# A change to a kernel

A Trainium2 kernel in raw Bass. Each change is traced through the code before it is run; then its result is given, and at the end why.

## The inputs

From the reference program:

~~~python
D_MODEL = 1024
BATCH = 1
SEQ = 1024
DEPTH = 2
CTX_LEN = 256
GRID_W = 64
Q_BLOCK = 128
ROPE_BASE = 10000.0
EPS = 1e-6
GQA_HEADS = 8
GQA_KV_HEADS = 2
GQA_HEAD_DIM = 64
MLA_HEADS = 8
MLA_Q_RANK = 256
MLA_KV_RANK = 128
MLA_NOPE_DIM = 64
MLA_ROPE_DIM = 32
MLA_V_DIM = 64
ATTN_WIDTH = GQA_HEADS * GQA_HEAD_DIM + MLA_HEADS * MLA_V_DIM
ATTN_SPLITS = (GQA_HEADS * GQA_HEAD_DIM, GQA_KV_HEADS * GQA_HEAD_DIM, GQA_KV_HEADS * GQA_HEAD_DIM,
               MLA_Q_RANK, MLA_KV_RANK, MLA_ROPE_DIM, ATTN_WIDTH)
ATTN_IN = (GQA_HEADS + 2 * GQA_KV_HEADS) * GQA_HEAD_DIM + MLA_Q_RANK + MLA_KV_RANK + MLA_ROPE_DIM + ATTN_WIDTH
HY_WIDTH = D_MODEL
HY_ORDER = 2
HY_SHORT = 3
HY_BANDS = 16
HY_EMB = 1 + 2 * HY_BANDS
HY_FFN = 64
HY_FAST_DECAY = 0.3
HY_SLOW_DECAY = 1.5
HY_DECAY_TARGET = 1e-2
CONV_CH = D_MODEL // 2
CONV_WIDTH = 31
SB_HEADS = 8
SB_HEAD_DIM = 64
SB_WIDTH = SB_HEADS * SB_HEAD_DIM
EV_IN = 2 * CONV_CH + 3 * SB_WIDTH
EV_OUT_IN = CONV_CH + SB_WIDTH
def setup_inputs(seed=0):
    out = dict(first_inputs(seed))
    for name, value in second_inputs(seed + 1).items():
        if name != "x":
            out[name + "_2"] = value
    return out
def setup_inputs(seed=0):
    import zlib
    import numpy as np
    out = dict(_drawn_inputs(seed))
    spreads = {}
    factors = {'attn_q_norm': 5.718,
     'attn_k_norm': 7.489,
     'mla_q_norm': 6.615,
     'hy_conv_b': 17.534,
     'hy_freq': 4.135,
     'ev_dw_b_2': 3.386,
     'ev_ln_b_2': 4.556,
     'ev_q_g_2': 3.668,
     'ev_k_g_2': 5.114,
     'od_rg_b_2': 25.375,
     'od_ig_b_2': 8.0,
     'hy_ffn_b2': 3.209}
    for name, (base, spread) in spreads.items():
        noise = np.random.default_rng([zlib.crc32(name.encode()), seed]).standard_normal(out[name].shape)
        drawn = base * np.exp(spread * noise) if base else spread * noise
        out[name] = __import__('jax').numpy.asarray(drawn.astype(out[name].dtype))
    for name, factor in factors.items():
        out[name] = (out[name] * factor).astype(out[name].dtype)
    return out
~~~

## The kernel

This version passes the check below. Parts that the changes do not touch are left out, as marked.

~~~python
from contextlib import ExitStack
import math
import numpy as np
import concourse.bass as bass
from concourse import mybir
F32 = mybir.dt.float32
I32 = mybir.dt.int32
ALU = mybir.AluOpType
ACT = mybir.ActivationFunctionType
AX = mybir.AxisListType
P = 128
D = 1024
KT = D // P
L = 1024
TT = L // P
NC = 512
CTX = 256
EPS = 1e-6
GQ, GKV, HD = 8, 2, 64
# ... lines 20 to 27 left out
C_GATE = C_PE + ROPE
# ... lines 29 to 31 left out
def row(v, n):
    return v.partition_broadcast(n)
# ... lines 34 to 36 left out
def signals(n):
    return n + START
def tools(nc, ctx, tag):
    used, fresh = [], []
    def sb(name, shape, dt=F32):
        return ctx.enter_context(nc.sbuf_tensor(f"{tag}_{name}", shape, dt))
    def pb(name, shape, dt=F32):
        return ctx.enter_context(nc.psum_tensor(f"{tag}_{name}", shape, dt))
    def sem(name, software=False):
        if software:
            fresh.append(nc.alloc_semaphore(f"{tag}_{name}"))
            return fresh[-1]
        used.append(ctx.enter_context(nc.semaphore(f"{tag}_{name}")))
        return used[-1]
# ... lines 51 to 75 left out
    def __init__(self, eng, sem, start=0):
        self.eng, self.sem, self.start, self.n = eng, sem, start, 0
# ... lines 78 to 83 left out
        sb, pb, sem, begin = tools(nc, ctx, "const")
# ... lines 85 to 94 left out
EXPERTS = GROUPS * PER_GROUP
MODS_AT_ONCE = P // 32
HY_FFN, HY_BANDS = 64, 16
# ... lines 98 to 100 left out
        sb, _, sem, _ = tools(nc, ctx, "proj_early")
# ... lines 102 to 110 left out
        sb, _, sem, _ = tools(nc, ctx, "query_early")
# ... lines 112 to 120 left out
def load_projection(sp, d, early):
# ... lines 122 to 128 left out
    wv = d["attn_w_in"][0].rearrange("(kt p) n -> p kt n", p=P)
# ... lines 130 to 132 left out
def load_queries(sp, d, early):
# ... lines 134 to 137 left out
    wv = d["attn_w_in"][0].rearrange("(kt p) n -> p kt n", p=P)
    for c, (a, b) in enumerate(Q_CHUNKS):
        to = early.w_q[:, :, :] if c == 0 else early.w_gate[:, :, a - C_GATE:b - C_GATE]
# ... lines 141 to 147 left out
def stage_modulations(nc, d, svec, early):
    Q = MODS_AT_ONCE
# ... lines 150 to 154 left out
    with ExitStack() as ctx:
        sb, pb, sem, begin = tools(nc, ctx, "mod")
        weights = sb("weights", [P, KT, Q * NC])
        bias, rows = sb("bias", [P, NC]), sb("rows", [P, NC])
# ... lines 159 to 161 left out
        cols = sb("cols", [HY_FFN, 3])
# ... lines 163 to 245 left out
def modulate_group(nc, acc, svec, weights, kts=range(KT)):
    width = weights.shape[2] // MODS_AT_ONCE
    for kt in kts:
        for j in range(MODS_AT_ONCE):
            mm = nc.tensor.matmul(acc[32 * j:32 * (j + 1), :], svec[:, kt, :], weights[:, kt, j * width:(j + 1) * width],
                                  start=(kt == 0), stop=(kt == KT - 1))
    return mm
def attention_project(nc, tag, d, ident, src, n_tiles, key0, vec, with_queries, early, queries):
    S = 2
# ... lines 255 to 270 left out
    with ExitStack() as ctx:
        sb, pb, sem, begin = tools(nc, ctx, tag)
# ... lines 273 to 276 left out
        cols, gain = sb("cols", [P, 3, KT]), sb("gain", [P, KT])
# ... lines 278 to 332 left out
        with nc.Block() as block:
# ... lines 334 to 413 left out
            def _(act):
# ... lines 415 to 418 left out
                def modulate(n, s):
                    act.wait_ge(turned, signals((n * S + s) * 2 + 1))
                    for kt in range(4):
                        last = nc.scalar.activation(hT[:, s, kt, :], turn[:, 0, kt, :], ACT.Identity,
                                                    bias=cols[:, 0, kt:kt + 1], scale=gain[:, kt:kt + 1])
                    last.then_inc(hT_act, 1)
# ... lines 425 to 485 left out
            def _(dve):
# ... lines 487 to 509 left out
                def modulate(n, s):
                    dve.wait_ge(turned, signals((n * S + s) * 2 + 2))
                    for kt in range(4, KT):
                        last = nc.vector.tensor_scalar(hT[:, s, kt, :], turn[:, 1, kt - 4, :], gain[:, kt:kt + 1],
                                                       cols[:, 0, kt:kt + 1], ALU.mult, ALU.add)
                    last.then_inc(hT_dve, 1)
# ... lines 516 to 681 left out
def stage_attention(nc, d, ident, ahead, rooms, svec):
# ... lines 683 to 700 left out
    with ExitStack() as ctx:
        sb, pb, sem, begin = tools(nc, ctx, "att")
# ... lines 703 to 705 left out
        total, both, inv = sb("total", [P, PAIR, NCH]), sb("both", [P, SET]), sb("inv", [P, SET])
# ... lines 707 to 723 left out
        weighted, oT_low, oT_high, backed, added, inverted, o_done = (
# ... lines 725 to 728 left out
        with nc.Block() as block:
# ... lines 730 to 765 left out
            def _(pool):
                def body(n, i, seg):
                    for s in range(2):
                        pool.wait_ge(o_done, signals(n * SETS + (s + 1) * (SETS // 2)))
                        cols = bass.ds(i * (2 * HD) + (seg[0] + s) * HD, HD)
# ... lines 771 to 789 left out
            def _(act):
# ... lines 791 to 814 left out
                def store_mod(m):
                    layer, at = mod_columns(m)
                    act.wait_ge(mod_summed, signals(m + 1))
                    for q in range(MODS_AT_ONCE):
                        to = layer * 3 * D + at + q * P
                        act.dma_start(d["mods"][:, to:to + P], mod_rows[32 * q:32 * q + 3, :]).then_inc(mod_stored, 16)
# ... lines 821 to 841 left out
                act.wait_ge(mod_stored, signals(16 * MODS_AT_ONCE * LATE_MODS))
            @block.vector
            def _(dve):
# ... lines 845 to 861 left out
                def invert(n, k):
                    dve.wait_ge(added, signals(n * SETS + (k + 1)))
                    dve.wait_ge(o_done, signals(n * SETS + k))
                    nc.vector.reciprocal(inv[:, :], both[:, :]).then_inc(inverted, 1)
                def normalise(n, k):
# ... lines 867 to 871 left out
                    nc.vector.tensor_tensor(o[:, s, k % 2 * SET:(k % 2 + 1) * SET, :],
                                            acc[:, BACK_AT:BACK_AT + SET * HD].rearrange("p (t e) -> p t e", e=HD),
                                            inv[:, :].unsqueeze(2).to_broadcast([P, SET, HD]), ALU.mult).then_inc(o_done, 1)
                def add_mod(m):
                    dve.wait_ge(mod_bias_in, signals(16 * MODS_AT_ONCE * (m + 1)))
                    dve.wait_ge(mod_made, signals(m + 1))
                    dve.wait_ge(mod_stored, signals(16 * MODS_AT_ONCE * m))
                    nc.vector.tensor_tensor(mod_rows[:, :], acc[:, MOD_AT:MOD_AT + P], mod_bias[:, :], ALU.add).then_inc(mod_summed, 1)
# ... lines 880 to 912 left out
            def _(pe):
                def score(n, j, c, here, following):
# ... lines 915 to 917 left out
                    cols = slice(t * P, (t + 1) * P)
# ... lines 919 to 926 left out
                    nc.tensor.matmul(scores(j, c), qT[e, s, cols], kT[e, s, CHUNKS[c]], start=True, stop=True).then_inc(scored[c], 1)
                def weigh(n, k, lump):
                    s = k // 2
                    if lump == 0:
# ... lines 931 to 933 left out
                        if not (isinstance(n, int) and n == 0 and k == 0):
                            pe.wait_ge(o_done, signals(n * SETS + k))
# ... lines 936 to 953 left out
                def modulate(m):
                    pe.wait_ge(mod_in, signals(16 * (m + 1)))
                    modulate_group(nc, acc[:, MOD_AT:MOD_AT + P], svec, mod_w[:, :, :]).then_inc(mod_made, 1)
# ... lines 957 to 997 left out
def three_parts(eng, n_tiles, front, ahead, middle, back, after, prepare=None):
# ... lines 999 to 1030 left out
    for kt in range(KT):
# ... lines 1032 to 1042 left out
def load_out_weights(sp, w, weights, w_in, c):
    cols = slice(c * NC, (c + 1) * NC)
    sp.dma_start(weights[:, :, cols], w.rearrange("(kt p) n -> p kt n", p=P)[:, :, cols]).then_inc(w_in[c], 16)
def weights_ahead(nc, ctx, tag, w):
    sb, _, sem, _ = tools(nc, ctx, f"{tag}_early")
# ... lines 1048 to 1052 left out
def project_out(nc, tag, ident, src, gate, w, gain, resid, dst, final_w=None, norm=None, route=None, early=None, ahead=None):
    S = 2
    planes = len(src.shape) == 3
    with ExitStack() as ctx:
        sb, pb, sem, begin = tools(nc, ctx, tag)
# ... lines 1058 to 1064 left out
        if norm is not None:
            shift, scale, norm_w, hT = norm
            xn = sb("xn", [P, S, D])
            cols, h_gain = sb("cols", [P, 3, KT]), sb("h_gain", [P, KT])
# ... lines 1069 to 1094 left out
        with nc.Block() as block:
            @block.sync
            def _(sp):
# ... lines 1098 to 1125 left out
                sp.dma_start(gain_row[:, :], row(gain, P)).then_inc(rows_in, 16)
                if final_w is not None:
                    sp.dma_start(final_row[:, :], row(final_w, P)).then_inc(rows_in, 16)
# ... lines 1129 to 1171 left out
            def _(act):
# ... lines 1173 to 1189 left out
                def write_out(n, s):
                    act.wait_ge(h_turned, signals(n * S + (s + 1)))
                    act.wait_ge(gain_ready, signals(1))
                    for kt in range(H_ACT):
                        last = nc.scalar.activation(hT[:, kt, rows_of(n, s)], h_turn[:, s % H, kt, :], ACT.Identity,
                                                    bias=cols[:, 0, kt:kt + 1], scale=h_gain[:, kt:kt + 1])
# ... lines 1196 to 1198 left out
                else:
                    for n, v in enumerate((shift, scale, norm_w)):
                        act.dma_start(cols[:, n, :], columns(v), allow_slow_non_contiguous=True).then_inc(cols_in, 16)
# ... lines 1202 to 1208 left out
            def _(dve):
                dve.sem_inc(summed, S)
                dve.sem_inc(scaled, 2)
# ... lines 1212 to 1242 left out
                def write_out(n, s):
                    dve.wait_ge(h_turned, signals(n * S + (s + 1)))
                    for kt in range(H_ACT, KT):
                        last = nc.vector.tensor_scalar(hT[:, kt, rows_of(n, s)], h_turn[:, s % H, kt, :], h_gain[:, kt:kt + 1],
                                                       cols[:, 0, kt:kt + 1], ALU.mult, ALU.add)
# ... lines 1248 to 1250 left out
                def prepare():
# ... lines 1252 to 1258 left out
                    nc.vector.scalar_tensor_tensor(h_gain[:, :], cols[:, 1, :], 1.0, cols[:, 2, :], ALU.add,
# ... lines 1260 to 1277 left out
            def _(pe):
                pe.sem_inc(product, 2 * S)
                pe.sem_inc(turned, 2 * S)
# ... lines 1281 to 1332 left out
HY_PARTS = 3
# ... lines 1334 to 1340 left out
def stage_hyena_project(nc, d, ident, hT, svec, early, conv):
    CH_TILES = D // P
# ... lines 1343 to 1345 left out
    PAIRS = HY_PARTS * CH_TILES // 2
# ... lines 1347 to 1352 left out
    def made(r, name):
        return signals(PER * r + (ORDER if r else FIRST_ORDER).index(name) + 1)
# ... lines 1355 to 1357 left out
    with ExitStack() as ctx:
        sb, pb, sem, begin = tools(nc, ctx, "hyp")
# ... lines 1360 to 1365 left out
        kept = sb("kept", [P, NC])
        sums = sb("sums", [P, 3, NC])
# ... lines 1368 to 1374 stand in the diff
        m_acc = pb("m_acc", [P, NC])
        m_in = sem("m_in", software=True)
        m_bias_in, m_stored, m_product, m_summed = (sem(n) for n in ("m_bias_in", "m_stored", "m_product", "m_summed"))
# ... lines 1378 to 1383 left out
        wv = d["hy_w_in"][0].rearrange("(kt p) n -> p kt n", p=P)
# ... lines 1385 to 1390 left out
        upper, lower = slice(0, KH), slice(KH, KT)
        early_l, late_l = slice(0, NC), slice(NC, L)
        begin(conv.sems)
        with nc.Block() as block:
            @block.sync
            def _(sp):
                def load(n):
                    i, s = n // 2 + 1, n % 2
                    sp.wait_ge(product, signals(PER * (2 * n + 2)))
                    sp.dma_start(weights[:, s, :, :], wv[:, :, i * D + s * NC:i * D + (s + 1) * NC]).then_inc(w_in[s], 16)
# ... lines 1401 to 1408 left out
                def bias(g):
                    layer, c = divmod(g, 6 * D // NC)
                    if g:
                        sp.wait_ge(m_summed, signals(g))
                    for j in range(Q):
                        cols = slice(c * NC + j * P, c * NC + (j + 1) * P)
                        sp.dma_start(m_bias[32 * j:32 * (j + 1), :], row(d["mod_b_2"][layer, cols], 32)).then_inc(m_bias_in, 16)
                def store_mod(g):
                    sp.wait_ge(m_summed, signals(g + 1))
                    for j in range(Q):
                        to = 6 * D + g * NC + j * P
                        sp.dma_start(d["mods"][:, to:to + P], m_rows[32 * j:32 * j + 3, :]).then_inc(m_stored, 16)
                bias(0)
                load_filter(sp, d, conv)
                for r in range(PAIRS):
# ... lines 1424 to 1433 stand in the diff
                store(PAIRS - 1, 1)
                for t in range(TT):
# ... lines 1436 to 1438 left out
                sp.wait_ge(m_stored, signals(16 * Q * MODS))
# ... lines 1440 to 1443 left out
            def _(pool):
# ... lines 1445 to 1447 left out
                for g in range(MODS):
                    layer, c = divmod(g, 6 * D // NC)
                    pool.wait_ge(m_product, signals(g))
                    wv2 = d["mod_w_2"][layer].rearrange("(p kt) n -> p kt n", kt=KT)
                    pool.dma_start(m_weights[:, :, :], wv2[:, :, c * NC:(c + 1) * NC]).then_inc(m_in, 16)
                pool.wait_ge(m_in, 16 * MODS)
            @block.scalar
            def _(act):
# ... lines 1456 to 1460 left out
                def centre(r, e):
# ... lines 1462 to 1465 left out
                    nc.scalar.activation(u[:, e, :], whole[:, e, :], ACT.Identity, bias=taps[:, TAPS, m:m + 1],
# ... lines 1467 to 1474 left out
                for r in range(PAIRS):
# ... lines 1476 to 1481 left out
                empty(PAIRS - 1, 0)
                empty(PAIRS - 1, 1)
# ... lines 1484 to 1490 left out
            def _(dve):
                def right_sum(to, a, b, op):
                    nc.vector.tensor_tensor(right[:, to, :, :], a, b, op).then_inc(right_made, 1)
                    dve.wait_ge(right_made, signals(to + 1))
# ... lines 1495 to 1529 left out
                def modulation(g):
                    dve.wait_ge(m_product, signals(g + 1))
                    dve.wait_ge(m_bias_in, signals(16 * Q * (g + 1)))
                    if g:
                        dve.wait_ge(m_stored, signals(16 * Q * g))
                    nc.vector.tensor_tensor(m_rows[:, :], m_acc[:, 0:P], m_bias[:, :], ALU.add).then_inc(m_summed, 1)
# ... lines 1536 to 1546 left out
                for r in range(PAIRS):
# ... lines 1548 to 1553 left out
                    if r:
                        empty(r - 1, 0)
                    dve.wait_ge(product, made(r, "12"))
# ... lines 1557 to 1563 stand in the diff
                    join(r, DONE_V7, sums[:, V7, :], acc[:, C_BANK, :], sums[:, U2, :])
                    join(r, DONE_22, whole[:, 1, late_l], acc[:, D_BANK, :], sums[:, V7, :])
                    ahead = r % 2 == 1 and r + 1 < PAIRS
                    if ahead:
                        left_sums(r // 2 + 1)
                    dve.wait_ge(product, made(r, "4s"))
                    join(r, DONE_12, whole[:, 0, late_l], acc[:, A_BANK, :], sums[:, V5, :])
# ... lines 1571 to 1577 stand in the diff
                empty(PAIRS - 1, 0)
                empty(PAIRS - 1, 1)
# ... lines 1580 to 1587 left out
            def _(pe):
# ... lines 1589 to 1593 left out
                def pair(r):
# ... lines 1595 to 1597 left out
                    one, two = slice(c, c + P), slice(WIDE + c, WIDE + c + P)
# ... lines 1599 to 1633 left out
                        by_12()
                        turning(r - 1, 1)
# ... lines 1636 to 1646 stand in the diff
                    pe.wait_ge(conved, signals(q + 1))
                    for half, emptied in enumerate((uT_act, uT_dve)):
# ... lines 1649 to 1654 left out
                def modulation(g):
                    pe.wait_ge(m_in, 16 * (g + 1))
                    if g:
                        pe.wait_ge(m_summed, signals(g))
                    modulate_group(nc, m_acc[:, 0:P], svec, m_weights).then_inc(m_product, 1)
# ... lines 1660 to 1662 left out
                for r in range(PAIRS):
                    pair(r)
                for t in range(TT):
                    for s in range(2):
                        if t:
                            pe.wait_ge(gated, signals(2 * t + s - 1))
                        else:
                            pe.wait_ge(joined, joins(PAIRS - 1, (DONE_12, DONE_21)[s]))
# ... lines 1671 to 1675 left out
                        if t == 0:
                            turning(PAIRS - 1, s)
def hyena_weights(nc, d, ctx):
    sb, _, sem, _ = tools(nc, ctx, "hyp_early")
# ... lines 1680 to 1682 left out
    def load(sp):
        sp.dma_start(tap_rows[0:TAPS * rows, :], d["hy_conv_w"][0].rearrange("j (q p) -> (j q) p", p=P)).then_inc(taps_in, 16)
        sp.dma_start(tap_rows[TAPS * rows:, :], d["hy_conv_b"].rearrange("a (q p) -> (a q) p", p=P)).then_inc(taps_in, 16)
        wv = d["hy_w_in"][0].rearrange("(kt p) n -> p kt n", p=P)
        for s in range(2):
            sp.dma_start(weights[:, s, :, :], wv[:, :, s * NC:(s + 1) * NC]).then_inc(w_in[s], 16)
# ... lines 1689 to 1691 left out
        sb, _, sem, _ = tools(nc, ctx, "lc_early")
# ... lines 1693 to 1699 left out
def load_filter(sp, d, conv):
# ... lines 1701 to 1708 left out
    sp.dma_start(conv.deltas[:, :], row(d["k_deltas"][0:CCH], P)).then_inc(conv.deltas_in, 16)
    sp.dma_start(conv.fwd[:, :, :, :, :], d["k_fwd"]).then_inc(conv.mats_in, 16)
def stage_long_conv(nc, d, conv):
    with ExitStack() as ctx:
        sb, pb, sem, begin = tools(nc, ctx, "lc")
# ... lines 1714 to 1776 left out
        with nc.Block() as block:
# ... lines 1778 to 1903 left out
            def _(act):
                def load_deltas(j):
                    act.dma_start(deltas[:, :], row(d["k_deltas"][bass.ds(j * CCH, CCH)], P)).then_inc(deltas_in, 16)
# ... lines 1907 to 2096 left out
SBW = SBH * SBD
PAIRS = SBW // P
def stage_even_project(nc, d, ident, hT, early):
    CT = CONV_CH // P
    LAG = CONV_W - 1
    NQK = 2 * PAIRS
    with ExitStack() as ctx:
        sb, pb, sem, begin = tools(nc, ctx, "evp")
        weights, w_in, tap_rows, taps_in = early
        taps = sb("taps", [P, CT, CONV_W])
        bias = sb("bias", [P, CT])
# ... lines 2108 to 2133 left out
        wv = d["ev_in_w_2"][0].rearrange("(kt p) n -> p kt n", p=P)
        LN_STEPS = 2
        begin()
        with nc.Block() as block:
            @block.sync
            def _(sp):
                def load(chunk, slot):
                    sp.dma_start(weights[:, slot, :, :], wv[:, :, chunk * NC:(chunk + 1) * NC]).then_inc(w_in[slot], 16)
                sp.dma_start(bias[:, :], columns(d["ev_dw_b_2"][0]), allow_slow_non_contiguous=True).then_inc(bias_in, 16)
# ... lines 2143 to 2146 left out
                sp.dma_start(ln_g[:, :], row(d["ev_ln_g_2"][0], P)).then_inc(rows_in, 16)
                sp.dma_start(ln_b[:, :], row(d["ev_ln_b_2"][0], P)).then_inc(rows_in, 16)
# ... lines 2149 to 2151 left out
                for c, dst in enumerate((d["QT2"], d["KT2"])):
                    for m in range(PAIRS):
                        sp.wait_ge(qk_normed, signals(c * PAIRS + m + 1))
# ... lines 2155 to 2166 left out
            def _(pe):
# ... lines 2168 to 2193 left out
                for m in range(NQK):
                    slot = (2, 0)[m // PAIRS]
                    pe.wait_ge(w_in[slot], signals(16 * (1 + m // PAIRS)))
# ... lines 2197 to 2200 left out
                    channels(banks(m), slot, m % PAIRS).then_inc(qk_made, 1)
# ... lines 2202 to 2220 left out
            def _(act):
# ... lines 2222 to 2230 left out
                def inverse_root(m):
                    act.wait_ge(mean_made, signals(m + 1))
                    act.wait_ge(qk_normed, signals(m))
                    nc.scalar.activation(r[:, :], mean[:, :, :].rearrange("p c n -> p (c n)"), ACT.Ln, bias=eps[:, :])\
# ... lines 2235 to 2253 left out
            def _(pool):
# ... lines 2255 to 2261 left out
                for h in range(2):
                    b = slice(h * SBD, (h + 1) * SBD)
# ... lines 2264 to 2272 left out
            def _(dve):
# ... lines 2274 to 2281 left out
                def convolve(ct, a, b):
                    for j in range(a, b):
                        before = u[:, ct % 2, j:j + L]
                        if j == 0:
                            ins = nc.vector.tensor_scalar(conv[:, ct, :], before, taps[:, ct, 0:1], bias[:, ct:ct + 1],
# ... lines 2287 to 2292 left out
                def head_norm(m):
# ... lines 2294 to 2296 left out
                    b, c = banks(m), m // PAIRS
# ... lines 2298 to 2333 left out
def even_weights(nc, d, ctx):
    sb, _, sem, _ = tools(nc, ctx, "evp_early")
    weights, tap_rows = sb("weights", [P, 3, KT, NC]), sb("tap_rows", [CONV_W, CONV_CH])
    w_in, taps_in = [sem(f"w_in{s}") for s in range(3)], sem("taps_in")
    def load(sp):
        sp.dma_start(tap_rows[:, :], d["ev_dw_w_2"][0]).then_inc(taps_in, 16)
        wv = d["ev_in_w_2"][0].rearrange("(kt p) n -> p kt n", p=P)
        for c in (1, 0, 2):
# ... lines 2342 to 2348 stand in the diff
        qT, kT = sb("qT", [P, 2, L]), sb("kT", [P, 2, L])
        v = sb("v", [P, TT, SBW])
        stay, take = sb("stay", [P, 2, 2, L]), sb("take", [P, 2, 2, L])
        left = sb("left", [P, 2, L + 1])
        weight, weightT = sb("weight", [P, 2, 2, L]), sb("weightT", [P, 2, 2, TT, P])
# ... lines 2354 to 2362 stand in the diff
        turned, emptied, weighted, oT_out, backed, o_done = (
            sem(n) for n in ("turned", "emptied", "weighted", "oT_out", "backed", "o_done"))
        def keys(u):
            return (u % TT + 1) * P
        def groups(u):
            n = u % TT + 1
# ... lines 2369 to 2374 stand in the diff
            def _(sp):
                def load(n):
                    s, rows = n % 2, slice(n * P, (n + 1) * P)
# ... lines 2378 to 2386 left out
                for n in range(PAIRS):
                    if n + 2 < PAIRS:
                        load(n + 2)
                    sp.wait_ge(o_done, signals((n + 1) * TT))
                    dst = d["uo"][:, CONV_CH + n * P:CONV_CH + (n + 1) * P].rearrange("(t p) e -> p t e", p=P)
                    sp.dma_start(dst, o[:, n % 2, :, :]).then_inc(stored[n % 2], 16)
                for s in range(2):
                    sp.wait_ge(stored[s], signals(16 * len(range(s, PAIRS, 2))))
            @block.gpsimd
# ... lines 2396 to 2401 stand in the diff
                    s, e = u % 2, keys(u)
                    act.wait_ge(scored, signals(u + 1))
# ... lines 2404 to 2416 left out
                for u in range(STEPS):
                    empty(u)
                    if u + 2 < STEPS:
                        sigmoids(u + 2)
            @block.vector
            def _(dve):
                def weigh(u):
# ... lines 2424 to 2431 left out
                    dve.wait_ge(sig_take, signals(u + 1))
                    if u >= 2:
# ... lines 2434 to 2439 stand in the diff
                        dve.wait_ge(backed, signals(u - 1))
                    nc.vector.tensor_copy(oT[:, u % 2, :], outT[:, 0:P]).then_inc(oT_out, 1)
                def take_out(u):
                    n, t = divmod(u, TT)
# ... lines 2444 to 2446 left out
                    nc.vector.tensor_copy(o[:, n % 2, t, :], out[:, 0:P]).then_inc(o_done, 1)
                dve.wait_ge(after_in, signals(16))
                nc.vector.tensor_scalar(barred[:, :], ident[:, :], BARRED, None, ALU.mult).then_inc(barred_ready, 1)
                dve.wait_ge(consts, signals(2))
                weigh(0)
# ... lines 2452 to 2457 stand in the diff
                        take_out(u - 2)
                take_turned(STEPS - 1)
                take_out(STEPS - 2)
                take_out(STEPS - 1)
            @block.tensor
            def _(pe):
                def score(u):
                    n, t = divmod(u, TT)
# ... lines 2466 to 2470 left out
                    for a in range(0, e, NC):
                        b = min(a + NC, e)
                        for h in range(2):
                            rows = slice(h * SBD, (h + 1) * SBD)
                            nc.tensor.matmul(scores[:, h, a:b], qT[rows, s, t * P:(t + 1) * P], kT[rows, s, a:b],
                                             start=True, stop=(b < e))
# ... lines 2477 to 2482 stand in the diff
                        at = turns_before(u) + i
                        if at >= 2:
                            pe.wait_ge(emptied, signals(at - 1))
                        for a in range(m):
# ... lines 2487 to 2492 stand in the diff
                    if u:
                        pe.wait_ge(oT_out, signals(u))
                    for k in range(t + 1):
                        for h in range(2):
                            rows = slice(h * SBD, (h + 1) * SBD)
                            mm = nc.tensor.matmul(outT[rows, 0:P], v[:, k, n * P + h * SBD:n * P + (h + 1) * SBD],
                                                  weightT[:, u % 2, h, k, :], start=(k == 0), stop=(k == t))
                    mm.then_inc(weighted, 1)
                def back(u):
# ... lines 2502 to 2507 stand in the diff
                score(1)
                pe.wait_ge(v_in, signals(16))
                for u in range(STEPS):
                    turn_weights(u)
                    if u + 2 < STEPS:
# ... lines 2513 to 2517 left out
                multiply(STEPS - 1)
                back(STEPS - 2)
                back(STEPS - 1)
LRU_BLOCKS = 8
LRU_W = 4
LRU_C = 8.0
def stage_recurrence(nc, d, ident, hT, gain, resid, dst, norm, route):
# ... lines 2525 to 2527 left out
    with ExitStack() as ctx:
        sb, pb, sem, begin = tools(nc, ctx, "lru")
# ... lines 2530 to 2532 left out
        taps, cols = sb("taps", [P, LRU_W, KT]), sb("cols", [P, 4, KT])
# ... lines 2534 to 2540 left out
        px, py, pr, pi = (pb(n, [P, 2, NC]) for n in ("px", "py", "pr", "pi"))
# ... lines 2542 to 2571 left out
        wv = d["od_in_w_2"][0].rearrange("(kt p) n -> p kt n", p=P)
# ... lines 2573 to 2586 left out
        with nc.Block() as block:
            @block.sync
            def _(sp):
                def load(i, m):
                    at = i * (SL * P) + m * P
                    for v, base in enumerate((D, 0)):
                        sp.dma_start(weights[:, m, v, :, :], wv[:, :, bass.ds(at + base, P)]).then_inc(w_in[m], 16)
# ... lines 2594 to 2596 left out
                for m in range(SL):
                    load(0, m)
                    if m == 0:
# ... lines 2600 to 2602 left out
                        for n, v in enumerate(("od_conv_b_2", "od_rg_b_2", "od_ig_b_2", "od_lam_2")):
                            sp.dma_start(cols[:, n, :], columns(d[v][0]), allow_slow_non_contiguous=True).then_inc(cols_in, 16)
# ... lines 2605 to 2609 left out
                sp.dma_start(gain_row[:, :], row(gain, P)).then_inc(gain_in, 16)
# ... lines 2611 to 2718 left out
            def _(act):
                act.wait_ge(cols_in, signals(16 * 8))
                nc.scalar.activation(e[:, :], cols[:, 3, :], ACT.Abs).then_inc(rate_abs, 1)
# ... lines 2722 to 2734 left out
                def back(i, m):
# ... lines 2736 to 2739 left out
                    nc.scalar.activation(r[:, :], flat(pr), ACT.Sigmoid, bias=cols[:, 1, at]).then_inc(r_ready, 1)
                    act.wait_ge(driven, signals(q))
                    nc.scalar.activation(gi[:, :], flat(pi), ACT.Sigmoid, bias=cols[:, 2, at]).then_inc(i_ready, 1)
# ... lines 2743 to 2760 left out
                def write_out(t):
                    act.wait_ge(h_turned, signals(t + 1))
                    for kt in range(H_ACT):
                        last = nc.scalar.activation(hT[:, kt, t * P:(t + 1) * P], h_turn[:, kt, :], ACT.Identity,
                                                    bias=n_cols[:, 0, kt:kt + 1], scale=h_gain[:, kt:kt + 1])
# ... lines 2766 to 2777 left out
            def _(dve):
# ... lines 2779 to 2823 left out
                dve.sem_inc(summed, 2)
# ... lines 2825 to 2874 left out
LANES = 4
MB = P // LANES
BLOCKS = TOP * L // MB + EXPERTS - 1
STEPS = -(-BLOCKS // LANES)
# ... lines 2879 to 2883 left out
def moe_blocks(nc, d, tag, ident, head, layer, scores_in, dest, gate, tokens, vecs, owners, changes, w1, w3, w2, w_in, gain, resid,
               resid_rows, resid_in):
    S = 2
    with ExitStack() as ctx:
        sb, pb, sem, begin = tools(nc, ctx, tag)
        shift, scale, norm_w = vecs
        cols, h_gain = sb("cols", [P, 3, KT]), sb("h_gain", [P, KT])
# ... lines 2891 to 2901 left out
        x_in = [sem(f"x_in{s}", software=True) for s in range(S)]
# ... lines 2903 to 2936 left out
        bias, few = head[:, 0:EXPERTS], head[:, EXPERTS:]
        iota, earlier = carve([P, P]), carve([P, P])
# ... lines 2939 to 2942 left out
        best, index = carve([P, TT]), carve([P, TT])
# ... lines 2944 to 2969 left out
        with nc.Block() as block:
            @block.sync
            def _(sp):
# ... lines 2973 to 2993 left out
                for n, v in enumerate((shift, scale, norm_w)):
                    sp.dma_start(cols[:, n, :], v.rearrange("(p kt) -> p kt", kt=KT)).then_inc(cols_in, 16)
                sp.dma_start(gain_row[:, :], row(gain, P)).then_inc(gain_in, 16)
# ... lines 2997 to 3014 left out
                sp.wait_ge(h1_made, signals(STEPS))
                sp.dma_start(resid_rows[:, :, :], resid.rearrange("(t p) c -> p t c", p=P)).then_inc(resid_in, 16)
                for l in range(LANES):
                    for m in range(PARTS):
                        for h in range(2):
                            sp.wait_ge(w_in[l][m][h], signals(16 * STEPS + (16 if m == 0 else 0)))
            @block.gpsimd
            def _(pool):
# ... lines 3023 to 3029 left out
                def gather(n, s, first=False):
# ... lines 3031 to 3035 left out
                    pool.sem_inc(asked, 1)
# ... lines 3037 to 3187 left out
            def _(act):
                def rows(n, s, first=False):
# ... lines 3190 to 3193 left out
                    for kt in range(4):
                        last = nc.scalar.activation(xT[:, kt, :], turn[:, 0, kt, :], ACT.Identity,
                                                    bias=cols[:, 0, kt:kt + 1], scale=h_gain[:, kt:kt + 1])
# ... lines 3197 to 3218 left out
                for s in range(S):
                    act.wait_ge(y_out[s], signals(16 * STEPS // S))
# ... lines 3221 to 3305 left out
def moe_combine(nc, d, tag, ident, y, x, x_in, dst, dest, gate, norm=None):
    S = 4
    with ExitStack() as ctx:
        sb, pb, sem, begin = tools(nc, ctx, tag)
# ... lines 3310 to 3312 left out
        y_in = [sem(f"y_in{s}", software=True) for s in range(S)]
        if norm is not None:
# ... lines 3315 to 3318 left out
            cols, h_gain = sb("cols", [P, 3, KT]), sb("h_gain", [P, KT])
# ... lines 3320 to 3330 left out
        with nc.Block() as block:
# ... lines 3332 to 3367 left out
            def _(act):
# ... lines 3369 to 3374 left out
                def write_out(t):
                    act.wait_ge(h_turned, signals(t + 1))
                    for kt in range(H_ACT):
                        last = nc.scalar.activation(hT[:, kt, tile(t)], h_turn[:, t % H, kt, :], ACT.Identity,
                                                    bias=cols[:, 0, kt:kt + 1], scale=h_gain[:, kt:kt + 1])
# ... lines 3380 to 3393 left out
            def _(dve):
# ... lines 3395 to 3412 left out
                def write_out(t):
                    dve.wait_ge(h_turned, signals(t + 1))
                    for kt in range(H_ACT, KT):
                        last = nc.vector.tensor_scalar(hT[:, kt, tile(t)], h_turn[:, t % H, kt, :], h_gain[:, kt:kt + 1],
                                                       cols[:, 0, kt:kt + 1], ALU.mult, ALU.add)
                    last.then_inc(h_dve, 1)
                if norm is not None:
                    dve.wait_ge(cols_turned, signals(1))
                    nc.vector.tensor_copy(cols[:, :, :].rearrange("p v kt -> p (v kt)"), col_turn[:, :]).then_inc(cols_ready, 1)
                    dve.wait_ge(cols_ready, signals(1))
                    nc.vector.scalar_tensor_tensor(h_gain[:, :], cols[:, 1, :], 1.0, cols[:, 2, :], ALU.add,
# ... lines 3424 to 3449 left out
def ffn_norm(d, layer):
    at = 6 * D * (layer + 1)
    mods = d["mods"][2]
    return mods[at + 3 * D:at + 4 * D], mods[at + 4 * D:at + 5 * D], d["ffn_norm_g_2"][layer]
def stage_experts(nc, d, ident, head, layer, scores, room, src, dst, norm=None):
    mods = d["mods"][2]
    at = 6 * D * (layer + 1)
    g2 = mods[at + 5 * D:at + 6 * D]
# ... lines 3458 to 3460 left out
        sb, _, sem, _ = tools(nc, ctx, f"moe{layer}")
# ... lines 3462 to 3477 left out
def rotary_table(width):
    grid, quarter = 64, width // 4
    rows, cols = np.arange(L) // grid, np.arange(L) % grid
    freq = (np.float32(10000.0) ** (-np.arange(quarter, dtype=np.float32) / np.float32(quarter))).astype(np.float32)
    by_row, by_col = rows[:, None].astype(np.float32) * freq, cols[:, None].astype(np.float32) * freq
# ... lines 3483 to 3513 left out
SCRATCH = {
    "mods": (3, 18 * D), "QT": (NH, QD, L), "KT": (GKV + MH, QD, KEYS), "V": (GKV + MH, VB, KEYS // VB, HD),
# ... lines 3516 to 3518 left out
    "h2": (L, D), "y_rows": (STEPS * P, D),
}
def program(nc, d):
    for name, shape in SCRATCH.items():
        d[name] = nc.dram_tensor(f"scratch_{name}", shape, F32).ap()
    mods = d["mods"]
    def mod(vector, n):
        return mods[vector, n * D:(n + 1) * D]
    C, C2 = 0, 2
    with ExitStack() as ctx:
        ident = ctx.enter_context(nc.sbuf_tensor("ident", [P, P], F32))
        head = ctx.enter_context(nc.sbuf_tensor("router_head", [P, EXPERTS + PER_GROUP], F32))
        stage_constants(nc, d, ident, head)
        svec = ctx.enter_context(nc.sbuf_tensor("svec", [P, KT, 32], F32))
        with ExitStack() as outer:
            early = Projection(nc, outer)
            stage_modulations(nc, d, svec, early)
            stage_attention_project(nc, d, ident, early)
        with ExitStack() as outer:
            conv = Filter(nc, outer)
            with nc.sbuf_tensor("hy_hT", [P, KT, L], F32) as hT, ExitStack() as inner:
                hyp_early, hyp_ahead = hyena_weights(nc, d, inner)
                with ExitStack() as inmost:
# ... lines 3542 to 3544 left out
                    stage_attention(nc, d, ident, ahead, rooms, svec)
                    project_out(nc, "ao", ident, d["o0"], d["gate0"], d["attn_w_out"][0], mod(C, 2), d["x"][0], d["x1"],
                                norm=(mod(C, 3), mod(C, 4), d["norm_w"][1], hT), early=early, ahead=hyp_ahead)
                stage_hyena_project(nc, d, ident, hT, svec, hyp_early, conv)
            stage_long_conv(nc, d, conv)
        with nc.sbuf_tensor("ev_hT", [P, KT, L], F32) as hT, ExitStack() as inner:
# ... lines 3551 to 3554 left out
        scores = ctx.enter_context(nc.sbuf_tensor("router_scores", [P, TT, EXPERTS], F32))
        route = (d["router_w_2"], d["h2"], scores)
# ... lines 3557 to 3563 stand in the diff
            stage_recurrence(nc, d, ident, hT, mod(C2, 14), d["xb0"], d["xa1"], ffn_norm(d, 1), route)
            stage_experts(nc, d, ident, head, 1, scores, hT, d["xa1"], d["out"][0])
# ... lines 3566 to 3577 left out
~~~

## The check

Each version is built for the chip and then run in the instruction-level simulator with its race detector on. The run must end, and the outputs must be finite and agree with the reference within bounds. A version can fail by a data race, a semaphore race, a deadlock, NaN or inf, wrong values, a read of memory that it has not written, or a refusal by the build. The simulator fills memory that was never written with NaN and refuses most reads of bytes that still belong to an earlier tile. The race detector takes semaphore waits and drains, with what follows from them, as order. Queue order serves between TensorE's matmuls and transposes, except in the row-tile case below; on another engine it does not order a compute instruction's write after an earlier compute instruction's read, whatever the distance. It also counts as data races, when nothing orders them, two engines on one PSUM bank and 32-partition quadrant, reads included; two matmuls from different row tiles of one tiling mode into one bank and quadrant; and two Pool instructions in which different Q7 cores both read or both write the same 16 partitions, the cores being counted from each operand's start partition. A wait on an engine's compute instruction covers its earlier compute instructions. Most reads of SBUF or PSUM bytes last written under another tensor's name are refused, padding included.

## Change 1, to the kernel above

~~~diff
--- before.py
+++ after.py
@@ -1368,7 +1368,7 @@
         u = sb("u", [P, 2, L])
         uT = sb("uT", [P, 2, TT, P])
         gate = sb("gate", [P, 2, NC])
-        Q, MODS = MODS_AT_ONCE, 2 * 6 * D // NC
+        Q, MODS = MODS_AT_ONCE, 6 * D // NC
         m_weights, m_bias, m_rows = sb("m_weights", [P, KT, NC]), sb("m_bias", [P, P]), sb("m_rows", [P, P])
         acc = pb("acc", [P, 4, NC])
         turn = pb("turn", [P, 2, 4, P])
@@ -1424,10 +1424,9 @@
                     if r:
                         store(r - 1, 0)
                         store(r - 1, 1)
-                    for g in (2 * r, 2 * r + 1):
-                        store_mod(g)
-                        if g + 1 < MODS:
-                            bias(g + 1)
+                    store_mod(r)
+                    if r + 1 < MODS:
+                        bias(r + 1)
                     if r % 2:
                         load(r // 2)
                 store(PAIRS - 1, 0)
@@ -1557,7 +1556,7 @@
                     join(r, DONE_11, whole[:, 0, early_l], acc[:, A_BANK, :], kept[:, :])
                     if r:
                         empty(r - 1, 1)
-                    modulation(2 * r)
+                    modulation(r)
                     dve.wait_ge(product, made(r, "1t"))
                     join(r, DONE_V5, sums[:, V5, :], acc[:, D_BANK, :], sums[:, U2, :])
                     dve.wait_ge(product, made(r, "3t"))
@@ -1571,7 +1570,6 @@
                     if ahead:
                         last_left_sum(r // 2 + 1)
                     sides_of(r, 0)
-                    modulation(2 * r + 1)
                     dve.wait_ge(product, made(r, "4t"))
                     join(r, DONE_21, whole[:, 1, early_l], acc[:, B_BANK, :], sums[:, V7, :])
                     sides_of(r, 1)
@@ -1636,11 +1634,10 @@
                     else:
                         by_12()
                         by_2t()
-                    modulation(2 * r)
+                    modulation(r)
                     by_1t()
                     by_3t()
                     by_4s()
-                    modulation(2 * r + 1)
                     by_4t()
                 def turning(r, e):
                     q = 2 * r + e
@@ -2342,7 +2339,7 @@
             sp.dma_start(weights[:, c, :, :], wv[:, :, c * NC:(c + 1) * NC]).then_inc(w_in[c], 16)
     return (weights, w_in, tap_rows, taps_in), (load, w_in + [taps_in])
 BARRED = -2.0 ** 40
-def stage_stick_breaking(nc, d, ident, ahead):
+def stage_stick_breaking(nc, d, ident, ahead, svec):
     STEPS = PAIRS * TT
     with ExitStack() as ctx:
         sb, pb, sem, begin = tools(nc, ctx, "sba")
@@ -2354,9 +2351,15 @@
         zeros = sb("zeros", [P, L])
         after, barred = sb("after", [P, P]), sb("barred", [P, P])
         oT, o = sb("oT", [P, 2, P]), sb("o", [P, 2, TT, P])
+        Q, MODS, MOD_TILES = MODS_AT_ONCE, 6 * D // NC, (3, 5, 7)
+        assert MODS == PAIRS * len(MOD_TILES)
+        m_weights, m_bias, m_rows = sb("m_weights", [P, KT, NC]), sb("m_bias", [P, P]), sb("m_rows", [P, P])
+        m_in, m_stored = sem("m_in", software=True), sem("m_stored", software=True)
+        m_product, m_summed, m_free = sem("m_product"), sem("m_summed"), sem("m_free")
         scores = pb("scores", [P, 2, L])
         turn = pb("turn", [P, 2, 4, P])
         outT, out = pb("outT", [P, NC]), pb("out", [P, NC])
+        m_acc = out[:, P:2 * P]
         v_in, after_in, consts, barred_ready = sem("v_in"), sem("after_in"), sem("consts"), sem("barred_ready")
         head_in, stored = ([sem(f"{n}{s}") for s in range(2)] for n in ("head_in", "stored"))
         scored, sig_stay, sig_take, scanned, weighed = (sem(n) for n in ("scored", "sig_stay", "sig_take", "scanned", "weighed"))
@@ -2369,6 +2372,9 @@
             return [(h, g, min(4, n - g)) for h in range(2) for g in range(0, n, 4)]
         def turns_before(u):
             return sum(len(groups(a)) for a in range(u))
+        def mod_of(u):
+            n, t = divmod(u, TT)
+            return n * len(MOD_TILES) + MOD_TILES.index(t) if t in MOD_TILES else None
         begin(ahead[1])
         with nc.Block() as block:
             @block.sync
@@ -2396,6 +2402,24 @@
             def _(pool):
                 nc.gpsimd.memset(zeros[:, :], 0.0).then_inc(consts, 1)
                 nc.gpsimd.memset(left[:, :, L:], 1.0).then_inc(consts, 1)
+                wv = d["mod_w_2"][1].rearrange("(p kt) n -> p kt n", kt=KT)
+                def store_mod(g):
+                    pool.wait_ge(m_summed, signals(g + 1))
+                    for j in range(Q):
+                        to = (6 + 6) * D + g * NC + j * P
+                        pool.dma_start(d["mods"][:, to:to + P], m_rows[32 * j:32 * j + 3, :]).then_inc(m_stored, 16)
+                    pool.wait_ge(m_stored, 16 * Q * (g + 1))
+                for g in range(MODS):
+                    if g:
+                        pool.wait_ge(m_product, signals(g))
+                    pool.dma_start(m_weights[:, :, :], wv[:, :, g * NC:(g + 1) * NC]).then_inc(m_in, 16)
+                    if g:
+                        store_mod(g - 1)
+                        pool.sem_inc(m_free, 1)
+                    for j in range(Q):
+                        cols = slice(g * NC + j * P, g * NC + (j + 1) * P)
+                        pool.dma_start(m_bias[32 * j:32 * (j + 1), :], row(d["mod_b_2"][1, cols], 32)).then_inc(m_in, 16)
+                store_mod(MODS - 1)
             @block.scalar
             def _(act):
                 def sigmoids(u):
@@ -2434,6 +2458,12 @@
                         dve.wait_ge(turned, signals(turns_before(u - 1)))
                     nc.vector.tensor_tensor(weight[:, s, :, L - e:], take[:, s, :, L - e:], left[:, :, L - e + 1:], ALU.mult)\
                         .then_inc(weighed, 1)
+                def add_mod(g):
+                    dve.wait_ge(m_product, signals(g + 1))
+                    dve.wait_ge(m_in, (16 + 16 * Q) * (g + 1))
+                    if g:
+                        dve.wait_ge(m_free, signals(g))
+                    nc.vector.tensor_tensor(m_rows[:, :], m_acc, m_bias[:, :], ALU.add).then_inc(m_summed, 1)
                 def take_turned(u):
                     dve.wait_ge(weighted, signals(u + 1))
                     if u >= 2:
@@ -2452,6 +2482,8 @@
                 for u in range(STEPS):
                     if u + 1 < STEPS:
                         weigh(u + 1)
+                    if mod_of(u) is not None:
+                        add_mod(mod_of(u))
                     if u:
                         take_turned(u - 1)
                     if u >= 2:
@@ -2477,6 +2509,11 @@
                     for h in range(2):
                         mm = nc.tensor.matmul(scores[:, h, e - P:e], barred[:, :], after[:, :], start=False, stop=True)
                     mm.then_inc(scored, 1)
+                def modulate(g):
+                    pe.wait_ge(m_in, (16 + 16 * Q) * (g + 1))
+                    if g:
+                        pe.wait_ge(m_summed, signals(g))
+                    modulate_group(nc, m_acc, svec, m_weights).then_inc(m_product, 1)
                 def turn_weights(u):
                     pe.wait_ge(weighed, signals(u + 1))
                     for i, (h, k, m) in enumerate(groups(u)):
@@ -2487,6 +2524,9 @@
                             c = L - keys(u) + (k + a) * P
                             last = nc.tensor.transpose(turn[:, at % 2, a, :], weight[:, u % 2, h, c:c + P], ident[:, :])
                         last.then_inc(turned, 1)
+                        if i == 1 and mod_of(u) is not None:
+                            pe.wait_ge(o_done, signals(u - 2))
+                            modulate(mod_of(u))
                 def multiply(u):
                     n, t = divmod(u, TT)
                     pe.wait_ge(emptied, signals(turns_before(u + 1)))
@@ -2502,6 +2542,8 @@
                     pe.wait_ge(oT_out, signals(u + 1))
                     if u:
                         pe.wait_ge(o_done, signals(u))
+                    if u + 2 < STEPS and mod_of(u + 2) is not None:
+                        pe.wait_ge(m_summed, signals(mod_of(u + 2) + 1))
                     nc.tensor.transpose(out[:, 0:P], oT[:, u % 2, :], ident[:, :]).then_inc(backed, 1)
                 pe.wait_ge(barred_ready, signals(1))
                 score(0)
@@ -3557,7 +3599,7 @@
         with nc.sbuf_tensor("od_hT", [P, KT, L], F32) as hT:
             with ExitStack() as inner:
                 early, ahead = weights_ahead(nc, inner, "eo", d["ev_out_w_2"][0])
-                stage_stick_breaking(nc, d, ident, ahead)
+                stage_stick_breaking(nc, d, ident, ahead, svec)
                 project_out(nc, "eo", ident, d["uo"], None, d["ev_out_w_2"][0], mod(C2, 8), d["x3"], d["xa0"],
                             norm=ffn_norm(d, 0) + (hT,), route=route, early=early)
             stage_experts(nc, d, ident, head, 0, scores, hT, d["xa0"], d["xb0"], norm=(mod(C2, 12), mod(C2, 13), d["mix_norm_g_2"][1], hT))
~~~

### Trace

1. Hunks in order.
   - Hyena `MODS` goes from 24 to 12.
   - SP does one `store_mod(r)` and one `bias(r + 1)` per pair.
   - DVE and PE keep `modulation(r)` and lose `modulation(2 * r + 1)`.
   - `stage_stick_breaking` gains `svec`, three SBUF tiles, software semaphores `m_in` and `m_stored`, plain semaphores `m_product`, `m_summed` and `m_free`, and `m_acc = out[:, P:2 * P]` in the existing `out` bank.
   - `mod_of` maps tiles 3, 5, 7 of each head pair to 0..11.
   - Pool gains the loads and stores. DVE gains `add_mod`. PE gains `modulate`, called inside `turn_weights` after group 1. `back` gains a wait on `m_summed`.
   - The caller passes `svec`.

2. Hyena counts. `PAIRS = 3 * 8 // 2 = 12`, so `modulation(r)` covers g = 0..11.
   - Pool loads 12 times and ends on `16 * MODS` = 192.
   - SP issues `bias(0)`, then at r `store_mod(r)` and `bias(r + 1)` under `if r + 1 < MODS`. At r = 11 no bias follows.
   - `signals(16 * Q * MODS)` equals 12 × 64 = 768 increments.
   - DVE at g waits for bias 64(g+1) and stores 64g. Bias g+1 waits for `m_summed` g+1, so no later increment can meet an earlier wait.

3. Which order went away with the removed hyena calls? The old PE call waited for the DVE sum 2r before `by_4t`, and the next pair's first call waited for sum 2r+1.
   - The next pair issues `turning(r - 1, 1)` before its modulation. That waits on `conved`, which needs `whole[:, 1]`, completed by `DONE_21`, the last join of the pair. So everything DVE joined in the previous pair is covered there.
   - Within a pair, `by_4s` fills A_BANK for `DONE_12`, and `DONE_11` reads that bank before the DVE modulation. The removed wait stood after `by_4s` and could not have guarded it.
   - The waits of the `by_*` helpers are in lines left out. Nothing printed makes `by_4t` depend on the removed call.

4. Do the columns arrive before their readers? Hyena now writes 6D..12D. The new stage writes `(6 + 6) * D + g * NC + j * P`, so 12D..18D, from `mod_w_2[1]`.
   - `project_out("eo")` reads vector 8 and `ffn_norm(d, 0)`, which is 9D..11D: hyena's part.
   - The first printed readers of 12D and above are `mod(C2, 12)` and `mod(C2, 13)` in `stage_experts`, after this stage. Pool's last `store_mod(MODS - 1)` waits for `m_stored` 768, so the stores have landed.

5. Pool by hand.
   - g = 0: weights +16, four biases +64, so `m_in` reaches 80.
   - g = 1: wait `m_product` 1, load weights (16 more), wait `m_summed` 1, four stores, wait `m_stored` 64, increment `m_free`, four biases. `m_in` reaches 160.
   - g = 11 ends at 960.
   - PE and DVE wait for 80(g+1). Weights g+1 go out only after `m_product` g+1, so PE has already seen the full 80(g+1). The DMA page's warning about several DMAs on one semaphore therefore does not bite. DVE waits for `m_product` first, by which time the threshold is met.
   - `m_in` and `m_stored` are software semaphores, waited on without `signals`, as hyena does for `m_in`. The other three use `signals`.

6. SBUF reuse.
   - `m_weights` is overwritten after `m_product` g, when its matmuls are done.
   - `m_bias` is overwritten after `m_summed` g, DVE's read.
   - `m_rows` is rewritten after `m_free` g, which Pool raises only behind its `m_stored` wait.
   - All 128 rows of bias and accumulator are written: j = 0..3 covers 32 partitions each.

7. PSUM bank of `out`: can PE write it while DVE reads it?
   - The tail `multiply(STEPS - 1)`, `back(STEPS - 2)`, `back(STEPS - 1)` places multiply(u-1) and back(u-2) in PE trip u, although lines 2513-2517 are left out. The DVE `take_out(u - 2)` in trip u agrees.
   - At u = 3, `turn_weights(3)` waits `signals(1)`: `take_out(0)` is done, and back(0) is the only transpose issued so far. After that PE modulates g = 0, and back(1) has `mod_of(3) = 0`, so it waits `m_summed` 1.
   - At u = 13 (n = 1, t = 5, g = 4), the wait is 11 outputs, covering back(10). back(11) waits `m_summed` 5.
   - At u = 31 (g = 11), the wait is 29, and back(29) waits 12.
   - Both directions are therefore ordered by semaphores.

8. Accumulation. `start=(kt == 0)` clears the `out` bank's bits per quadrant. The PSUM page states that only bits go, not data, and the transposed output there has already been read. The 32 matmuls run with no other write to that bank between them. They use all 128 rows, each j in its own quadrant, so no row-tile collision arises.

9. Deadlock? `add_mod(u)` sits on DVE before `take_turned(u - 1)` and `take_out(u - 2)`, and after `weigh(u + 1)`.
   - `weigh(u + 1)` needs the sigmoids of u+1, whose score was issued in PE trip u-1, and the turns through u-1. None of that depends on trip u's modulation.
   - The modulation needs `weighed` u (DVE trip u-1), `o_done` u-2 (take_out(u-3), trip u-1), ACT emptying, and Pool's load. Pool's bias waits on `m_summed` g, produced in an earlier trip.
   - back(u-2) then waits for `add_mod`, which DVE reaches without it.
   - Does `i == 1` always exist? t = 3 has `keys` of four tiles, giving one group per h, so i = 0 and 1. It closes with no cycle found.

10. Space. PSUM: `scores` 4 banks, `turn` 2, `outT` and `out` 1 each, 8 in all, unchanged. SBUF per partition:
    - Old stage tiles: 16384 (qT, kT) + 16384 (v) + 32768 (stay, take) + 8200 (left) + 32768 (weight, weightT) + 4096 + 1024 + 1024 + 8192 = 120840.
    - New tiles 16384 + 512 + 512 = 17408, giving 138248.
    - `od_hT` 32768 and the early output weights, 32768 by `load_out_weights`, give 203784. `ident` and `svec` bring 205320.
    - The SBUF page gives about 208 KiB, 212992 bytes, leaving 7672 for `router_head` and `router_scores` (32 bytes per expert). The expert count is not printed; at 64 experts this is under 3 KiB. It fits unless hidden tiles are large.

11. Operand legality. DVE takes one PSUM input and one SBUF input, both [128, 128] and starting at partition 0. Pool touches only SBUF and DRAM. The matmul output is 32 × 128 fp32, inside one bank. `svec` lives in the outermost context and was already read by hyena under that name.

12. Weighing. No fault was found. The riskiest new access is the `m_acc` accumulation in the bank shared with `back`, closed by `pe.wait_ge(o_done, signals(u - 2))` and `pe.wait_ge(m_summed, signals(mod_of(u + 2) + 1))`. Remaining doubt lies in the hidden hyena `by_*` waits and the SBUF margin. The forecast is a pass.

Verdict before the run: it passes the check (chance of passing: 85 in 100).

### Result

The version passed the check. It also gave the right result on a Trainium2 chip.

## Why change 1 passed

A near version failed with a data race:

~~~text
PsumBankConflict: PSUM bank conflict (core 0): PE WRITE(sba_out) and the earlier DVE READ(sba_out) both use PSUM bank 7, partitions 0-31, and nothing orders them: the earlier instruction is DVE instruction #2279 and engine PE is only synchronized with DVE instructions through #2277.
Prior Instruction I-17331 : DVE TensorCopy wait:S[sba_backed]>=2 out=[dt.float32@sba_o_set:[[2048, 128], [1, 128]]] in=[dt.float32@sba_out_set:[[512, 128], [1, 128]]]  update:S[sba_o_done]++1
[cut]
~~~

From that version to this one:

~~~diff
--- before.py
+++ after.py
@@ -2483,12 +2483,11 @@
                     if u + 1 < STEPS:
                         weigh(u + 1)
+                    if mod_of(u) is not None:
+                        add_mod(mod_of(u))
                     if u:
                         take_turned(u - 1)
                     if u >= 2:
                         take_out(u - 2)
-                    if u and mod_of(u - 1) is not None:
-                        add_mod(mod_of(u - 1))
                 take_turned(STEPS - 1)
-                add_mod(MODS - 1)
                 take_out(STEPS - 2)
                 take_out(STEPS - 1)
@@ -2527,4 +2526,5 @@
                         last.then_inc(turned, 1)
                         if i == 1 and mod_of(u) is not None:
+                            pe.wait_ge(o_done, signals(u - 2))
                             modulate(mod_of(u))
                 def multiply(u):
@@ -2543,4 +2543,6 @@
                     if u:
                         pe.wait_ge(o_done, signals(u))
+                    if u + 2 < STEPS and mod_of(u + 2) is not None:
+                        pe.wait_ge(m_summed, signals(mod_of(u + 2) + 1))
                     nc.tensor.transpose(out[:, 0:P], oT[:, u % 2, :], ident[:, :]).then_inc(backed, 1)
                 pe.wait_ge(barred_ready, signals(1))
~~~

The weak place is PSUM bank 7, `out`, which now holds both `back`'s transposes and `m_acc`. Without a wait, PE's modulation could write there while DVE's `take_out` is still reading an earlier transpose. The columns differ, but the check counts one bank and quadrant as a conflict, and the PSUM page agrees that a different address in the same bank and quadrant still collides.

The near version called `modulate(mod_of(u))` with no wait on `o_done`. Its message names a PE write to `sba_out` against a DVE TensorCopy. That is likely `take_out(0)` and the first matmul of `modulate(0)` in trip 3, though `START` is not printed. PE knew DVE through #2277, likely `weigh(3)`'s multiply, because `turn_weights(3)` waits on `weighed`. The copy is #2279, behind `take_turned(1)`.

Here `pe.wait_ge(o_done, signals(u - 2))` covers exactly that copy. `back(1)` comes only later.

The other direction is `add_mod`'s read against the next transpose. It is closed by `pe.wait_ge(m_summed, signals(mod_of(u + 2) + 1))`. It cannot deadlock, because DVE calls `add_mod(mod_of(u))` ahead of the `take_out(u - 2)` that needs that transpose. The near version's later `add_mod` with this wait is not run.

The trace in hindsight. The forecast was right. Step 7 decided it: at u = 3 the wait covers `take_out(0)`, at u = 13 eleven outputs, at u = 31 twenty-nine, and the matching `back` waits for 1, 5 and 12 sums. These recount correctly, as do 960, 768 and the 205320 bytes. Step 7's loop order rests on left-out PE lines, inferred from the tail calls. Step 3 left the hyena `by_*` helpers open, and step 10 guessed the expert count and took the early weights' size from `load_out_weights`. The pass settles these doubts for this build: the space sufficed, and the removed hyena calls took no needed order with them.

To carry over. When a change puts a second PE result into unused columns of a PSUM bank, check a wait in each direction between every PE write and every DVE read of that bank and quadrant, then check that DVE issues the reads in an order those waits allow.
